# A change to a kernel

A Trainium2 kernel in raw Bass for eight cores. Each change is traced through the code before it is run; then its result is given, and at the end why.

## The inputs

From the reference program:

~~~python
D_MODEL = 2048
BATCH = 1
SEQ = 16384
DEPTH = 1
MIX_WIDTH = D_MODEL
A_HEAD_DIM = 128
A_WIDTH = MIX_WIDTH // 2
A_HEADS = A_WIDTH // A_HEAD_DIM
A_PATTERNS = ((128, 1), (512, 4), (2048, 16))
B_HEAD_DIM = 64
B_WIDTH = MIX_WIDTH - A_WIDTH
B_HEADS = B_WIDTH // B_HEAD_DIM
B_KV_HEADS = 2
B_GROUP = B_HEADS // B_KV_HEADS
B_KV_WIDTH = B_KV_HEADS * B_HEAD_DIM
B_WINDOW = 128
IN_WIDTH = 3 * A_WIDTH + B_WIDTH + 2 * B_KV_WIDTH
FF_MULTIPLE = 256
D_FF = ((8 * D_MODEL + 3 * FF_MULTIPLE - 1) // (3 * FF_MULTIPLE)) * FF_MULTIPLE
BLOCK = 128
ROPE_THETA = 10000.0
ALPHA = (2 * DEPTH) ** 0.25
BETA = (8 * DEPTH) ** -0.25
LN_EPS = 1e-5
RMS_EPS = 1e-6
kernel_name = "hymba_dilated_sinkswa_deepnorm_swiglu"
def setup_inputs(seed: int = 0) -> dict:
    key = jax.random.key(seed)
    ks = jax.random.split(key, 14)
    f32 = jnp.float32
    x = jax.random.normal(ks[0], (BATCH, SEQ, D_MODEL), f32)
    col_scale = jnp.asarray(np.concatenate([
        np.ones(2 * A_WIDTH, np.float32), np.full(A_WIDTH, BETA, np.float32),
        np.ones(B_WIDTH + B_KV_WIDTH, np.float32), np.full(B_KV_WIDTH, BETA, np.float32)]))
    w_in = jax.random.normal(ks[1], (DEPTH, D_MODEL, IN_WIDTH), f32) * (D_MODEL ** -0.5) * col_scale
    b_in = 0.02 * jax.random.normal(ks[2], (DEPTH, IN_WIDTH), f32)
    sinks = 0.5 * jax.random.normal(ks[3], (DEPTH, B_HEADS), f32)
    g_mix_a = 1.0 + 0.02 * jax.random.normal(ks[4], (DEPTH, A_WIDTH), f32)
    g_mix_b = 1.0 + 0.02 * jax.random.normal(ks[5], (DEPTH, B_WIDTH), f32)
    w_out = jax.random.normal(ks[6], (DEPTH, MIX_WIDTH, D_MODEL), f32) * (MIX_WIDTH ** -0.5) * BETA
    ln1_g = 1.0 + 0.02 * jax.random.normal(ks[7], (DEPTH, D_MODEL), f32)
    ln1_b = 0.02 * jax.random.normal(ks[8], (DEPTH, D_MODEL), f32)
    w_up = jax.random.normal(ks[9], (DEPTH, D_MODEL, 2 * D_FF), f32) * (D_MODEL ** -0.5) * BETA
    w_down = jax.random.normal(ks[10], (DEPTH, D_FF, D_MODEL), f32) * (D_FF ** -0.5) * BETA
    ln2_g = 1.0 + 0.02 * jax.random.normal(ks[11], (DEPTH, D_MODEL), f32)
    ln2_b = 0.02 * jax.random.normal(ks[12], (DEPTH, D_MODEL), f32)
    return {"x": x, "w_in": w_in, "b_in": b_in, "sinks": sinks, "g_mix_a": g_mix_a,
            "g_mix_b": g_mix_b, "w_out": w_out, "ln1_g": ln1_g, "ln1_b": ln1_b,
            "w_up": w_up, "w_down": w_down, "ln2_g": ln2_g, "ln2_b": ln2_b}
~~~

## The kernel

This version passes the check below. Parts that the changes do not touch are left out, as marked.

~~~python
import math
from contextlib import ExitStack
import numpy as np
import concourse.bass as bass
import concourse.mybir as mybir
from concourse.bass_utils import run_bass_kernel_spmd
F32 = mybir.dt.float32
BF16 = mybir.dt.bfloat16
AF = mybir.ActivationFunctionType
ALU = mybir.AluOpType
NCORES = 8
S = 16384
D = 2048
TOK = S // NCORES
KC = D // 128
DFF = 5632
FC = DFF // 128
# ... lines 18 to 21 left out
TS = 512
# ... lines 23 to 29 left out
    def wait_ge(self, sem, value):
        if value > self.passed.get(sem, 0):
            self.passed[sem] = value
            self.eng.wait_ge(sem, value)
# ... lines 34 to 43 left out
NO = {t: n for n, t in enumerate(TILES)}
# ... lines 45 to 57 left out
def slot_of(kind, a):
    if kind == "k0":
        return a, 1
    if kind in ("kh", "kb"):
        return 3, 2
    if kind in ("vh", "vb"):
        return 4, 2
    if kind == "q":
        return Q_SLOT[a]
    if kind == "k1":
        return K_SLOT[a]
    return (7 + a, 2 - a) if a < 2 else (a % 2, 5 + a // 2)
TOGETHER = (8, 9, 10, 11)
def bank_of(n):
    return 3 + n - 8 if n in TOGETHER else n % 2 if n < 168 else 1 - n % 2
def before_of(n):
    if n in TOGETHER:
        return -1
    return n - 6 if n in (12, 13) else n - 2 if n < 168 else 167
LEAD, STEPS_B = 25, 64
ATT_B = [0] * 104
for si_ in range(STEPS_B):
    ATT_B[LEAD + (si_ + 1) * (95 - LEAD) // STEPS_B - 1] += 1
FIRST_B = [sum(ATT_B[:k]) for k in range(105)]
def step_b(si):
    return si // 32, (si % 32) // 2, si % 2 == 0
SQ_B = [172 + j for j in range(8)]
SQ_A = [180 + j for j in range(8)]
SUM_A = [186 + j // 3 for j in range(8)]
SCALE_0 = [182, 183, 184, 185, 186, 186, 187, 187] + [190 + i // 2 for i in range(8)]
TOTALS_B, ROOT_B, ROOT_A = 180, 181, 189
CH_ORDER = list(range(8, 16)) + list(range(8))
SQ_STEP = {1: [2, 2, 3, 3, 4, 4, 5, 5], 0: [6, 6, 7, 7, 8, 8, 9, 9]}
ROOT_STEP = {1: 6, 0: 10}
# ... lines 92 to 97 stand in the diff
def build(debug=False):
    nc = bass.Bass("TRN2", target_bir_lowering=False)
    dt = nc.dram_tensor
    xT_d = dt("xT", [2, 4, 128, KC * 512], F32, kind="ExternalInput").ap()
    xres_d = dt("xres", [KC, 128, TOK], F32, kind="ExternalInput").ap()
    ropeA_d = dt("ropeA", [2, 4, 128, 1024], F32, kind="ExternalInput").ap()
    ropeB_d = dt("ropeB", [4, 128, 1024], F32, kind="ExternalInput").ap()
    ropeBh_d = dt("ropeBh", [128, 256], F32, kind="ExternalInput").ap()
    maskA_d = dt("maskA", [128, 12 * 512], F32, kind="ExternalInput").ap()
    maskB_d = dt("maskB", [128, 3 * 512], F32, kind="ExternalInput").ap()
    consts_d = dt("consts", [128, 4 * 128], F32, kind="ExternalInput").ap()
    win_d = dt("win", [NCH_IN, 128, KC * 128], F32, kind="ExternalInput").ap()
    wva_d = dt("wva", [2, 128, KC * 512], F32, kind="ExternalInput").ap()
    bin_d = dt("bin", [128, NCH_IN], F32, kind="ExternalInput").ap()
    bva_d = dt("bva", [128, 1024], F32, kind="ExternalInput").ap()
    wout_d = dt("wout", [KC, 128, KC * 128], F32, kind="ExternalInput").ap()
    wup_d = dt("wup", [FC, 128, KC * 256], F32, kind="ExternalInput").ap()
    wdn_d = dt("wdn", [KC, 128, FC * 128], F32, kind="ExternalInput").ap()
    gmix_d = dt("gmix", [128, KC], F32, kind="ExternalInput").ap()
    lnp_d = dt("lnp", [128, 4 * KC], F32, kind="ExternalInput").ap()
    sinks_d = dt("sinks", [128, 8], F32, kind="ExternalInput").ap()
    outT_d = dt("outT", [KC, 128, TOK], F32, kind="ExternalOutput").ap()
    kvs_d = dt("kvs", [8, 128, 2 * TOK], BF16, kind="Internal").ap()
    vn_d = dt("vn", [8, 2 * TOK, 128], BF16, kind="Internal").ap()
    ys_d = dt("ys", [KC, 128, TOK], BF16, kind="Internal").ap()
    z_d = dt("zs", [KC, 128, 2 * TS], F32, kind="Internal").ap()
    x1s_d = dt("x1s", [KC, 128, TOK], F32, kind="Internal").ap()
    stack = ExitStack()
    with stack:
        ARENA_EL = 106400
        arena = stack.enter_context(nc.sbuf_tensor("arena", [128, ARENA_EL], BF16))
        PB = [stack.enter_context(nc.psum_tensor("pb%d" % i, [128, 512], F32)) for i in range(7)]
        PT = stack.enter_context(nc.psum_tensor("pt", [128, 1024], BF16))
        banks = [PB[i][:, :] for i in range(7)] + [PT[:, :].bitcast(F32)]
        def sem(name):
            return stack.enter_context(nc.semaphore(name))
# ... lines 134 to 148 left out
        IDENT, PERMA, PERMB, ONES = (cst[:, i * 128:(i + 1) * 128] for i in range(4))
# ... lines 150 to 190 left out
        vnat = take(17 * 128, BF16)
# ... lines 192 to 223 left out
        tmp1 = at(o_ab, TS, F32)
# ... lines 225 to 234 left out
        sq1 = take(TS, F32)
# ... lines 236 to 264 left out
        vt_full, vt_copied, gmix_set, esink_set = sem("vt_full"), sem("vt_copied"), sem("gmix_set"), sem("esink_set")
# ... lines 266 to 274 left out
        fin_dve, fin_act, ln1_dve, x_set = (sem(n) for n in ("fin_dve", "fin_act", "ln1_dve", "x_set"))
        m_full, copy_set, comb_set, us_set = (sem(n) for n in ("m_full", "copy_set", "comb_set", "us_set"))
        xs_dve, xs_pool, gate_set, h_set = (sem(n) for n in ("xs_dve", "xs_pool", "gate_set", "h_set"))
        dn_full, r_set, zz_set, zsq_set, acc_set = (sem(n) for n in ("dn_full", "r_set", "zz_set", "zsq_set", "acc_set"))
        cast_set, tot_full, ln2_dve, ln2_act, ln2_pool, mc_set = (
            sem(n) for n in ("cast_set", "tot_full", "ln2_dve", "ln2_act", "ln2_pool", "mc_set"))
# ... lines 281 to 306 left out
        OA, LA = [banks[5], banks[1]], banks[6]
# ... lines 308 to 345 left out
        def pe_tile(n):
# ... lines 347 to 356 left out
            if kind in VALUES:
# ... lines 358 to 365 left out
                for kc in range(KC):
                    ins = nc.tensor.matmul(pb, x_cols(half, tt, kc, s0, s0 + 128), w[:, kc * 512:(kc + 1) * 512],
                                           start=(kc == 0), stop=(kc == KC - 1))
                ins.then_inc(acc_full, 1)
            else:
                s, load = slot_of(kind, a)
                w = wsl[s]
                pe.wait_ge(w_in[s], 16 * load)
                for kc in range(KC):
                    if kind in ("kh", "vh"):
                        o, x = pb[:, 0:128].rearrange("p (a b) -> p a b", a=4), halo_x[:, :, kc, 480:512]
                    elif kind == "k0":
                        if kc % 8 == 0:
                            pe.wait_ge(xh_in[b][kc // 8], 16)
                        if kc == 8 and a == 0 and after_turn:
                            pe_turn(n - 1)
                            after_turn = False
                        o, x = pb, x_cols(0, b, kc, 0, 512)
                    else:
                        pe.wait_ge(xo_in[b], 16)
                        o, x = pb, x_cols(1, b, kc, 0, 512)
                    ins = nc.tensor.matmul(o, w[:, kc * 128:(kc + 1) * 128], x, start=(kc == 0), stop=(kc == KC - 1))
                ins.then_inc(acc_full, 1)
            if after_turn:
                pe_turn(n - 1)
        def pe_tiles_together():
            for half in range(2):
                pe.wait_ge(xh_in[1][half], 16)
                for n in TOGETHER:
                    kind, a, b = TILES[n]
                    s, load = slot_of(kind, a)
                    if half == 0:
                        pe.wait_ge(w_in[s], 16 * load)
                    for kc in range(8 * half, 8 * half + 8):
                        ins = nc.tensor.matmul(banks[bank_of(n)], wsl[s][:, kc * 128:(kc + 1) * 128],
                                               x_cols(0, b, kc, 0, 512), start=(kc == 0), stop=(kc == KC - 1))
                    if half == 1:
                        ins.then_inc(acc_full, 1)
                        if n > TOGETHER[0]:
# ... lines 405 to 419 stand in the diff
            kb = qb - 1 if prev else qb
            qv = q4[g].rearrange("p (a w) -> p a w", w=512)
            pe.wait_ge(rope_dve, 3 * TURN_NO[NO["q", 4 * g + 3, 3]])
            pe.wait_ge(vt_copied, 3)
            for e in range(2):
                s = 2 * si + e
                lo, hi = 64 * e, 64 * e + 64
                kk = kbh[lo:hi, :] if kb < 0 else kTB[lo:hi, 128 * kb:128 * kb + 128]
                if s >= 3:
                    pe.wait_ge(sb_exp, s - 2)
                nc.tensor.matmul(sB[s % 3].rearrange("p (a w) -> p a w", w=32), kk, qv[lo:hi, :, 32 * qb:32 * qb + 32],
                                 start=True, stop=True).then_inc(sb_full, 1)
        def pe_value_b(si):
            g, qb, prev = step_b(si)
            kb = qb - 1 if prev else qb
            pe.wait_ge(sb_mask, 2 * si + 2)
            if prev and si >= 2:
                pe.wait_ge(lb_sum, si // 2)
                pe.wait_ge(yb_set, si // 2)
            for e in range(2):
                v0 = (kb + 1) * 128 + 64 * e
                nc.tensor.matmul(PB[5][64 * e:64 * e + 64, :], vnat[:, v0:v0 + 64], pb4[(2 * si + e) % 4],
                                 start=prev, stop=not prev, skip_group_check=True)
            for e in range(2):
                ins = nc.tensor.matmul(PB[6][64 * e:64 * e + 64, :], ONES[:, 0:64], pb4[(2 * si + e) % 4],
                                       start=prev, stop=not prev, skip_group_check=True)
            ins.then_inc(ob_full, 1)
        def pe_query(r, lo, hi):
            h, k = r // 4, r % 4
            s, load = slot_of("qa", h)
            if lo == 0:
                pe.wait_ge(w_in[s], 16 * load)
                if r == 0:
                    pe.wait_ge(acc_act, ACT_NO[166])
# ... lines 454 to 459 left out
            for kc in range(lo, hi):
                ins = nc.tensor.matmul(QA[r % 2], wsl[s][:, kc * 128:(kc + 1) * 128], x_cols(1, k, kc, 0, 512),
                                       start=(kc == 0), stop=(kc == KC - 1))
            if hi == KC:
                ins.then_inc(q_full, 1)
        def pe_score_a(u):
# ... lines 466 to 478 left out
            for j, (keys, vi, o, n, where) in enumerate(segs):
                q = qa[r % 2][:, 128 * where[1]:128 * where[1] + 128] if where[0] == "a" else query_view(qr[r % 3], where, n)
                ins = nc.tensor.matmul(sA[u % 3][:, o:o + n], keys, q, start=(j == 0), stop=(j == len(segs) - 1),
                                       skip_group_check=True)
            ins.then_inc(sa_full, 1)
        def pe_value_a(u):
            r, i = u // 6, u % 6
            h = r // 4
            ob, p_ = OA[r % 2], pba[i]
# ... lines 488 to 497 left out
            for j, (keys, vi, o, n, where) in enumerate(segs):
                ins = nc.tensor.matmul(query_view(ob, where, n), v_[:, vi * 128:(vi + 1) * 128], p_[:, o:o + n],
                                       start=(i == 0 and j == 0), stop=(i == 5 and j == len(segs) - 1), skip_group_check=True)
            ins.then_inc(pv_full, 1)
        def pe_sums_a(r):
# ... lines 503 to 507 left out
            for j in range(3):
                ins = nc.tensor.matmul(LA, ONES, psum[r % 2][j], start=(j == 0), stop=(j == 2))
            ins.then_inc(l_full, 1)
        def pe_square_sum(t, j):
# ... lines 512 to 519 left out
            src = kT[0][:, 512 * (j % 8):512 * (j % 8) + 512] if t == 0 else rq[j % 2]
            nc.tensor.matmul(pb, ONES, src, start=(j % 8 == 0), stop=(j % 8 == 7)).then_inc(ss_full, 1)
# ... lines 522 to 560 left out
        def pe_out_part(t, n, lo, hi, begins, ends):
# ... lines 562 to 572 left out
            for kc in range(lo, hi):
                ins = nc.tensor.matmul(out_bank(k), wo[n][:, kc * 128:(kc + 1) * 128], yt[t % 2][kc],
                                       start=(begins and kc == lo), stop=(ends and kc == hi - 1))
            if ends:
                ins.then_inc(o_full, 1)
        def pe_up(g, j):
# ... lines 579 to 616 left out
            for kc in range(8):
                ins = nc.tensor.matmul(pb, w[:, kc * 128:(kc + 1) * 128], x[:, kc * TS:(kc + 1) * TS],
                                       start=(j < 4 and kc == 0), stop=(j > 2 and kc == 7), skip_group_check=True)
            ins.then_inc(m_full, 1)
        def pe_totals(c):
# ... lines 622 to 624 left out
            if c >= 2:
                pe.wait_ge(ln2_dve, 64)
            nc.tensor.matmul(s0, ONES, accb[0], start=True, stop=True)
            nc.tensor.matmul(s1, ONES, accb[1], start=True, stop=True).then_inc(tot_full, 1)
        def pe_down(p, i, n, h, lo, hi):
# ... lines 630 to 640 left out
            for fc in range(lo, hi):
                ins = nc.tensor.matmul(banks[i % 3], w[:, fc * 128:(fc + 1) * 128], hrow[fc][:, h * TS:(h + 1) * TS],
                                       start=(fc == 0), stop=(fc == FC - 1), skip_group_check=True)
            if hi == FC:
                ins.then_inc(dn_full, 1)
        def pe_program():
# ... lines 647 to 721 left out
            for i, (n, h) in enumerate(TAIL):
# ... lines 723 to 729 left out
        def act_evict(n):
# ... lines 731 to 733 left out
            src = banks[bank_of(n)][:, 0:w]
# ... lines 735 to 744 left out
            nc.scalar.activation(out=dst, in_=like(src, dst), func=AF.Identity, bias=binb[:, ch:ch + 1],
# ... lines 746 to 823 left out
        def act_finish(c, scratch, part=None):
            mu, vr = norm_banks(c)
            if part != 1:
                act.wait_ge(fin_dve, 2 * c + 1)
                nc.scalar.activation(out=scratch, in_=mu, func=AF.Square).then_inc(fin_act, 1)
            if part == 0:
                return
            act.wait_ge(fin_dve, 2 * c + 2)
            nc.scalar.activation(out=vr, in_=vr, func=AF.Ln, bias=LN_EPS, scale=1.0).then_inc(fin_act, 1)
            act.wait_ge(fin_act, 3 * c + 2)
            nc.scalar.activation(out=vr, in_=vr, func=AF.Exp, scale=-0.5).then_inc(fin_act, 1)
# ... lines 835 to 846 left out
        def act_up_copy(g, i):
            src, dst = ((banks[0], c22[g % 2]), (banks[1], m2s), (banks[2], c11))[i]
# ... lines 849 to 860 left out
            nc.scalar.copy(out=dst, in_=src).then_inc(copy_set, 1)
# ... lines 862 to 883 left out
        def zz_of(p, n, h):
            if p == 0:
                return zr[(2 * n + h) % 4]
            return zr[n] if h == 0 else zx[n]
        def acc_no(j):
            return 60 * (j // 32) + 2 * max(j % 32 - 1, 0)
        def zsq_no(j):
            return 34 * (j // 32) + (2 * (j % 32 + 1) if j % 32 < 2 else j % 32 + 3)
        def act_sum_squares(p, j, n, h):
            z = zz_of(p, n, h)
            act.wait_ge(zz_set, j + 1)
            if n == 0:
                if p == 0:
                    act.wait_ge(st_full, 16)
                    act.wait_ge(sc_set, 64)
                else:
                    act.wait_ge(cast_set, 4)
                nc.scalar.copy(out=acc[h][0], in_=z).then_inc(zsq_set, 1)
                nc.scalar.activation(out=acc[h][1], in_=z, func=AF.Square).then_inc(zsq_set, 1)
                return
            if p == 0:
                q = sg[j % 2]
                act.wait_ge(h_set, 88)
                if n > 1:
                    act.wait_ge(acc_set, acc_no(j - 2))
            else:
                q = sq1
                act.wait_ge(fin_dve, 12)
                act.wait_ge(acc_set, acc_no(j - 1))
            nc.scalar.activation(out=q, in_=z, func=AF.Square).then_inc(zsq_set, 1)
        def act_ln2(m):
            h, n = m // 16, m % 16
            t, z = h, wk[m % 4]
            act.wait_ge(ln2_dve, 2 * m + 2)
            nc.scalar.activation(out=z, in_=z, func=AF.Identity, bias=lnp[:, 3, n:n + 1],
                                 scale=lnp[:, 2, n:n + 1]).then_inc(ln2_act, 1)
            act.wait_ge(ln2_act, m + 1)
            nc.scalar.dma_start(out=outT_d[n, :, t * TS:(t + 1) * TS], in_=z).then_inc(wk_out[m % 4], 16)
        def act_tail_copies(h):
            act.wait_ge(fin_act, 3 * (6 + h) + 3)
            act.wait_ge(dn_full, 62)
            for i in range(2):
# ... lines 926 to 935 stand in the diff
            for n in range(32):
                act_evict(n)
            act.wait_ge(small_in, 64)
            nc.scalar.activation(out=esink, in_=esink, func=AF.Exp).then_inc(esink_set, 1)
            act_evict(NO["kh", 0, 0])
            act_evict(NO["vh", 0, 0])
            for k in range(104):
                if TILES[HALO + k][0] not in VALUES:
                    act_evict(HALO + k)
                for si in range(FIRST_B[k], FIRST_B[k + 1]):
                    act_exp_b(si)
                    if si and si % 2 == 0:
                        act_inverse_b(si // 2 - 1)
                if FIRST_B[k + 1] == STEPS_B and ATT_B[k]:
                    act_inverse_b(31)
            for u in range(200):
                if u == 0:
                    act_query_a(0)
                if u < 192:
                    act_exp_a(u)
                if u >= 6 and u % 6 == 4 and u < 192:
                    act_inverse_a(u // 6 - 1)
                if u % 6 == 5 and u < 186:
                    act_query_a(u // 6 + 1)
                if u == 195:
                    act_inverse_a(31)
                for j in range(8):
                    if SQ_B[j] == u:
                        act_square(0, j)
                if u == ROOT_B:
                    act_root(0, 1)
                for j in range(8):
                    if SQ_A[j] == u:
                        act_square(0, 8 + j)
                if u == ROOT_A:
                    act_root(0, 0)
            for t in range(NT):
                for n in range(KC):
                    act_stats(16 * t + n)
                    if t and n in (2, 3):
                        act_finish(t - 1, sq1, n - 2)
                    for g in (1, 0):
                        for j in range(8):
                            if t + 1 < NT and SQ_STEP[g][j] == n:
                                act_square(t + 1, 8 * (1 - g) + j)
                        if t + 1 < NT and ROOT_STEP[g] == n:
                            act_root(t + 1, g)
                    for i in range(KC):
                        if t and LN1_STEP[t - 1][i] == n:
                            act_ln1(t - 1, i)
            for f in range(FC):
                act_up_copy(f, 0)
                if f == 0:
                    act_finish(3, sq1)
                act_up_copy(f, 1)
                act_up_copy(f, 2)
                act_silu(f, 0)
                act_silu(f, 1)
                if f < KC:
                    act_ln1(3, f)
            for i in range(32):
                n, h = i // 2, i % 2
                act_residual(i)
                act_sum_squares(0, i, n, h)
                nc.scalar.dma_start(out=z_d[n, :, h * TS:(h + 1) * TS], in_=zz_of(0, n, h)).then_inc(zd_out[i % 4], 16)
                if i < 16:
                    act_reload(2 * i)
                    act_reload(2 * i + 1)
# ... lines 1004 to 1012 stand in the diff
                    act_ln2(f - 1)
            for i, (n, h) in enumerate(TAIL):
                if i < 29:
                    act_residual(32 + i)
                if i == 29:
                    for j in range(29, 32):
                        act_residual(32 + j)
                    act_finish(6, tmp1)
# ... lines 1021 to 1035 stand in the diff
            kind, a, b = TILES[n]
            r = TURN_NO[n] - 1
            w = 128 if kind == "kh" else 512
            a_, b_, p_, q_ = t1[r % 2][:, 0:w], t2[:, 0:w], pre[r % 2][:, 0:w], turn_bank(n)[:, 0:w]
            if kind == "kh":
                tab = ropeBh
                dve.wait_ge(small_in, 64)
            elif kind in ("kb", "q"):
                tab = ropeB[b]
                dve.wait_ge(ropeB_in[b], 16)
            else:
                tab = ropeA[b]
                dve.wait_ge(ropeA_in[b], 16 if kind == "k0" else 32)
            if n >= 168:
                dve.wait_ge(q_dve, 4)
            dve.wait_ge(acc_act, ACT_NO[n])
            nc.vector.tensor_tensor(out=a_, in0=p_, in1=tab[:, 0:w], op=ALU.mult).then_inc(rope_dve, 1)
            dve.wait_ge(rot_full, r + 1)
            dve.wait_ge(rope_dve, 3 * r)
            nc.vector.tensor_tensor(out=b_, in0=q_, in1=tab[:, w:2 * w], op=ALU.mult).then_inc(rope_dve, 1)
            if kind == "k0":
                c = 8 * b + a
                dve.wait_ge(k0_out[c // 4 % 4], 64 * (c // 16))
            elif kind == "k1":
                c = 32 + 4 * a + b
                dve.wait_ge(o_out[c // 4 % 2], 64 * (c // 8))
            dst = turned_to(n)
            dve.wait_ge(rope_dve, 3 * r + 2)
            nc.vector.tensor_tensor(out=dst, in0=like(a_, dst), in1=like(b_, dst), op=ALU.add).then_inc(rope_dve, 1)
        def dve_value(n):
            kind, g, m = TILES[n]
            c = 16 * g + m
            if kind == "v0":
                dst = spill_v[c % 12]
                dve.wait_ge(v0_out[c // 4 % 3], 64 * (c // 12))
# ... lines 1071 to 1086 left out
        def dve_sums_b(b):
# ... lines 1088 to 1091 left out
            nc.vector.tensor_tensor(out=l_.rearrange("p (j q) -> p j q", j=4), in0=PB[6][:].rearrange("p (j q) -> p j q", j=4),
                                    in1=sink, op=ALU.add).then_inc(lb_sum, 1)
        def dve_finish_b(b):
# ... lines 1095 to 1097 left out
            nc.vector.tensor_tensor(out=yv, in0=PB[5][:].rearrange("p (a w) -> p a w", w=32),
# ... lines 1099 to 1124 left out
        def dve_turn_k(h, c):
# ... lines 1126 to 1130 left out
            src = kT[h % 2]
            if c == 0:
                nc.vector.tensor_copy(out=k1[h % 2][:, 0:128].rearrange("p (c i) -> p c i", c=4),
                                      in_=src[:, 0:TOK].rearrange("p (c w) -> p c w", c=4)[:, :, 480:512]).then_inc(k1_set, 1)
            nc.vector.tensor_copy(out=k1[h % 2][:, 128:].rearrange("p (b c i) -> p c b i", b=16, c=4)[:, c, :, :],
                                  in_=src[:, TOK + 512 * c:TOK + 512 * c + 512].rearrange("p (b i) -> p b i",
# ... lines 1137 to 1162 left out
        def dve_finish(c, scratch, part=None):
            mu, vr = norm_banks(c)
            if part != 1:
                if c < 3:
                    dve.wait_ge(zs_full, 2 * c + 1)
                elif c == 3:
                    dve.wait_ge(st_full, 16)
                else:
                    dve.wait_ge(tot_full, c - 3)
                nc.vector.tensor_scalar(out=mu, in0=mu, scalar1=1.0 / D, scalar2=None, op0=ALU.mult).then_inc(fin_dve, 1)
            if part == 0:
                return
            if c < 3:
                dve.wait_ge(zs_full, 2 * c + 2)
            elif c == 3:
                dve.wait_ge(st_full, 16)
            dve.wait_ge(fin_act, 3 * c + 1)
            nc.vector.scalar_tensor_tensor(out=vr, in0=vr, scalar=1.0 / D, in1=scratch, op0=ALU.mult,
                                           op1=ALU.subtract).then_inc(fin_dve, 1)
        def dve_ln1(t, n):
# ... lines 1183 to 1188 left out
            dve.wait_ge(fin_act, 3 * t + 3)
# ... lines 1190 to 1224 left out
        def dve_weights(g, i):
# ... lines 1226 to 1238 left out
            elif g == FC and i < 2:
                dve.wait_ge(acc_set, acc_no(30 + i))
# ... lines 1241 to 1248 left out
        def dve_x_sum(p, i, q):
            dst, x, y, op = (v if e == 3 else v[:, q * 1024:(q + 1) * 1024] for e, v in enumerate(x_sum(i)))
# ... lines 1251 to 1259 left out
        def dve_down(j, i, n, h):
            p, k = j // 32, 64 + j
            z = zz_of(p, n, h)
# ... lines 1263 to 1265 left out
                for s_ in range(4):
                    dve.wait_ge(zd_out[s_], 128)
            dve.wait_ge(r_set, j + 1)
            dve.wait_ge(dn_full, j + 1)
            if p == 0 and i >= 4:
                dve.wait_ge(zsq_set, zsq_no(j - 4))
                dve.wait_ge(acc_set, acc_no(j - 4))
            nc.vector.scalar_tensor_tensor(out=z, in0=xr[k % 4], scalar=ALPHA, in1=banks[i % 3], op0=ALU.mult,
                                           op1=ALU.add).then_inc(zz_set, 1)
            if n:
                q = sg[j % 2] if p == 0 else sq1
                dve.wait_ge(zz_set, j + 1)
                dve.wait_ge(zsq_set, zsq_no(j))
                nc.vector.tensor_tensor(out=acc[h][0], in0=acc[h][0], in1=z, op=ALU.add).then_inc(acc_set, 1)
                nc.vector.tensor_tensor(out=acc[h][1], in0=acc[h][1], in1=q, op=ALU.add).then_inc(acc_set, 1)
        def dve_cast(c):
            p, h = c // 2, c % 2
            i = [30, 31, 28, 31][c]
            dve.wait_ge(acc_set, acc_no(32 * p + i))
            if c:
                dve.wait_ge(tot_full, c)
            else:
                dve.wait_ge(ss_full, 64)
            if c == 3:
                dve.wait_ge(fin_dve, 14)
            for j in range(2):
                nc.vector.tensor_copy(out=accb[j], in_=acc[h][j]).then_inc(cast_set, 1)
        def dve_ln2(m):
            h, n = m // 16, m % 16
            mu, vr = stat_banks(h)
            z = wk[m % 4]
            dve.wait_ge(fin_act, 3 * (4 + h) + 3)
            dve.wait_ge(wk_in[m % 4], 16 * (8 + m // 4 + 1))
            nc.vector.tensor_tensor(out=z, in0=z, in1=mu, op=ALU.subtract).then_inc(ln2_dve, 1)
# ... lines 1300 to 1310 stand in the diff
        def dve_program():
            for n in range(HALO):
                if n and TILES[n - 1][0] in TURNED:
                    dve_turn(n - 1)
                if n == 48:
                    dve.wait_ge(small_in, 64)
                    nc.vector.tensor_scalar(out=gmix, in0=gmix, scalar1=32.0, scalar2=None, op0=ALU.mult).then_inc(gmix_set, 1)
                if TILES[n][0] in VALUES:
                    dve_value(n)
            for k in range(102):
                n = HALO + k
                if TILES[n - 1][0] in TURNED:
                    dve_turn(n - 1)
                if TILES[n][0] in VALUES:
                    dve_value(n)
                if k == 11:
# ... lines 1327 to 1333 stand in the diff
                    dve_mask_b(si)
                    if si and si % 2 == 0:
                        dve_finish_b(si // 2 - 1)
                if FIRST_B[k + 1] == STEPS_B and ATT_B[k]:
                    dve_sums_b(31)
                    dve_finish_b(31)
            dve_turn(167)
            for part in range(3):
                dve_query(0, part)
            for c in range(4):
                dve_turn_k(0, c)
            dve_turn(168)
            dve_turn(169)
            for u in range(200):
                r, i = u // 6, u % 6
                h, k = r // 4, r % 4
                if u < 192:
                    dve_mask_a(u)
                    if k >= 2 and i in (0, 2) and h + 1 < 8:
                        dve_turn_k(h + 1, 2 * (k - 2) + i // 2)
                    if i in (1, 3, 4) and r + 1 < 32:
                        dve_query(r + 1, (0, 0, 0, 1, 2)[i])
                    if i == 5 and r:
                        dve_product(r - 1)
                if u == 195:
                    dve_product(31)
                for j in range(16):
                    if SCALE_0[j] == u:
                        dve_scale(0, j)
            for t in range(NT):
                for n in range(KC):
                    dve_out(16 * t + n)
                    if t and n in (2, 3):
                        dve_finish(t - 1, sq1, n - 2)
# ... lines 1368 to 1372 left out
                    for i in range(8):
                        if t == NT - 1 and XS_STEP[i] == n:
                            dve_x_sum(0, 3 + i // 4, i % 4)
                    if t == NT - 1 and n in (13, 14):
                        dve_weights(0, n - 13)
            for i in range(2, 5):
                dve_weights(0, i)
            for g in range(FC):
                if g == 0:
                    dve_finish(3, sq1)
                for i in range(3):
                    dve_up(g, i)
                if g + 1 < FC:
                    dve_weights(g + 1, 0)
                dve_up(g, 3)
                if g < KC:
                    dve_ln1(3, g)
                dve_up(g, 4)
                dve_up(g, 5)
                dve_gate(g, 0)
                dve_gate(g, 1)
                if g + 1 < FC:
                    for i in range(1, 5):
                        dve_weights(g + 1, i)
            for i in range(32):
                if i == 31:
                    dve_cast(0)
                    dve_weights(FC, 0)
                dve_down(i, i, i // 2, i % 2)
                for q in range(20):
                    if XS_DOWN[q] == i:
                        dve_x_sum(1, (0, 3, 1, 2, 4)[q // 4], q % 4)
            for i in range(1, 5):
                dve_weights(FC, i)
# ... lines 1407 to 1417 stand in the diff
                if 1 <= g - FC <= 32:
                    dve_ln2(g - FC - 1)
                dve_up(g, 4)
                dve_up(g, 5)
                dve_gate(g, 0)
                dve_gate(g, 1)
                if g + 1 < 2 * FC:
                    for i in range(1, 5):
                        dve_weights(g + 1, i)
            for i, (n, h) in enumerate(TAIL):
                if i == 29:
                    dve_finish(6, tmp1)
                dve_down(32 + i, i, n, h)
# ... lines 1431 to 1446 stand in the diff
        def pool_y(t, lo, hi):
            dst = at(yt_o[t % 2] + lo * TS, (hi - lo) * TS, BF16).rearrange("p (c w) -> p c w", w=TS)
            nc.gpsimd.dma_start(out=dst, in_=ys_d[lo:hi, :, t * TS:(t + 1) * TS].rearrange("c p w -> p c w")).then_inc(y_in[2 * (t % 2) + (lo == 0)], 16)
        def pool_xh(tt, i):
            nc.gpsimd.dma_start(out=xh[tt][i], in_=xT_d[0, tt, :, i * KC * 256:(i + 1) * KC * 256]).then_inc(xh_in[tt][i], 16)
        def pool_rope_a(half, tt):
            nc.gpsimd.dma_start(out=ropeA[tt], in_=ropeA_d[half, tt]).then_inc(ropeA_in[tt], 16)
        def pool_xo(tt):
            nc.gpsimd.dma_start(out=xo[tt], in_=xT_d[1, tt]).then_inc(xo_in[tt], 16)
        def pool_sums_a(r, j):
            pool.wait_ge(sa_mask, 6 * r + 2 * j + 2)
            if r == 1 and j == 0:
                pool.wait_ge(rope_dve, 3 * TURN_NO[169])
                pool.wait_ge(rot_full, TURN_NO[169])
            elif r >= 2:
                pool.wait_ge(l_full, r - 1)
            dst, two = psum[r % 2][(0, 2, 1)[j]], p6[:, 1024 * j:1024 * j + 1024]
            if j == 1:
                pair, dst = two.rearrange("p (t a m) -> p t a m", t=2, a=4), by4(dst)
            else:
                w = 128 if j == 0 else 32
                pair, dst = two.rearrange("p (n t w) -> p t n w", t=2, w=w), dst.rearrange("p (n w) -> p n w", w=w)
            nc.gpsimd.tensor_tensor(out=dst, in0=pair[:, 0, :, :], in1=pair[:, 1, :, :], op=ALU.add).then_inc(ps_set, 1)
        WK_ALL = [16 * c for c in (22, 22, 21, 21)]
        def pool_x_sum(i, q):
            dst, x, y, op = x_sum(i)
            v = slice(q * 1024, (q + 1) * 1024)
            pool.wait_ge(x_set, 32)
            pool.wait_ge(ln1_dve, 64 if i == 0 else 72)
            if i == 2:
                pool.wait_ge(xs_pool, 4)
            nc.gpsimd.tensor_tensor(out=dst[:, v], in0=x[:, v], in1=y[:, v], op=op).then_inc(xs_pool, 1)
        def pool_z_sum(t, n):
            k = 16 * t + n
# ... lines 1481 to 1500 left out
        def pool_program():
# ... lines 1502 to 1618 left out
            pool.wait_ge(o_full, 64)
            for k in range(102):
                if k == 1:
                    pool.wait_ge(zs_set, 48)
                    pool.wait_ge(zs_full, 6)
                elif 2 <= k < 42:
                    pool.wait_ge(m_full, 7 * k + 3)
                    pool.wait_ge(us_set, 5 * k + 5)
                elif 42 <= k < 44:
                    pool.wait_ge(m_full, 7 * k + 3)
                    pool.wait_ge(us_set, 5 * k + 5)
                elif 44 <= k < 60:
                    pool.wait_ge(dn_full, 2 * (k - 44) + 2)
                elif k >= 60:
                    g = FC + k - 60
                    pool.wait_ge(m_full, 7 * g + 3)
                    pool.wait_ge(us_set, 5 * g + 5)
                if k < 42 or k >= 58:
                    f = k + 2 if k < 42 else k - 58
                    nc.gpsimd.dma_start(out=w2[k % 2][:, 0:2 * KC * 128], in_=wup_d[f]).then_inc(w2_in[k % 2], 16)
                else:
                    nc.gpsimd.dma_start(out=w2[k % 2], in_=wdn_d[k - 42]).then_inc(w2_in[k % 2], 16)
            for n in range(KC):
                if n < 2:
                    g = 2 * FC - 2 + n
                    pool.wait_ge(m_full, 7 * g + 3)
                    pool.wait_ge(us_set, 5 * g + 5)
                elif n == 2:
                    for s in range(4):
                        pool.wait_ge(wk_out[s], WK_ALL[s])
                    pool.wait_ge(m_full, 14 * FC)
                else:
                    pool.wait_ge(dn_full, 32 + 2 * (n - 3) + 2)
                nc.gpsimd.dma_start(out=w2[n % 3], in_=wdn_d[n]).then_inc(w2_in[n % 3], 16)
# ... lines 1653 to 1660 stand in the diff
        def sp_residual(k):
            if k in (64, 65, 66, 67, 96, 97, 98, 99):
                sp.wait_ge(h_set, 88 if k < 96 else 176)
                sp.wait_ge(m_full, 7 * FC * (1 if k < 96 else 2))
            if k >= 68:
                sp.wait_ge(zz_set, k - 64 - 3)
            elif k >= 4:
                sp.wait_ge(z_set, k - 3)
            if k < 64:
                src = xres_d[k % KC, :, k // KC * TS:(k // KC + 1) * TS]
            else:
                j = k - 64
                n, h = (j // 2, j % 2) if j < 32 else TAIL[j - 32]
                t = 2 * (j // 32) + h
                src = x1s_d[n, :, t * TS:(t + 1) * TS]
            nc.sync.dma_start(out=xr[k % 4], in_=src).then_inc(xr_in[k % 4], 16)
        def sp_keys(h):
            sp.wait_ge(o_out[h % 2], 64 * (5 + h // 2))
            if h == 1:
                sp.wait_ge(o_out[0], 512)
                sp.wait_ge(o_out[1], 512)
            if h >= 2:
                sp.wait_ge(sa_full, 24 * (h - 1))
                sp.wait_ge(k1_set, 5 * (h - 1))
            nc.sync.dma_start(out=kT[h % 2], in_=kvs_d[h]).then_inc(kT_in[h % 2], 16)
        def sp_values(h):
            if h >= 2:
                sp.wait_ge(pv_full, 24 * (h - 1))
            v3, src, done = vblk[h % 2].rearrange("p (b d) -> p b d", d=128), vn_d[h], v_in[h % 2]
            nc.sync.dma_start(out=v3[:, 17:33, :], in_=src[TOK:2 * TOK].rearrange("(b m) d -> m b d", m=128)).then_inc(done, 16)
            nc.sync.dma_start(out=v3[:, 33:37, :],
                              in_=src[0:TOK].rearrange("(k j m) d -> m k j d", k=4, j=4)[:, :, 3, :]).then_inc(done, 16)
            nc.sync.dma_start(out=v3[:, 37:69, :].rearrange("p (x a) d -> p x (a d)", a=4),
                              in_=src.rearrange("(x m a) d -> m x (a d)", m=128, a=4)).then_inc(done, 16)
            for c in range(4):
                nc.sync.dma_start(out=v3[32 * c:32 * c + 32, 0, :], in_=src[512 * c + 480:512 * c + 512, :]).then_inc(done, 16)
                nc.sync.dma_start(out=v3[32 * c:32 * c + 32, 1:17, :],
                                  in_=src[TOK + 512 * c:TOK + 512 * c + 512].rearrange("(b i) d -> i b d", i=32)).then_inc(done, 16)
# ... lines 1699 to 1706 left out
        def sp_store_values(n):
# ... lines 1708 to 1710 left out
            src = spill_o[c % 8] if half else spill_v[c % 12]
            sp.wait_ge(acc_val, VAL_NO[n])
            nc.sync.dma_start(out=vn_d[4 * g:4 * g + 4, r0:r0 + 128, :].rearrange("h p d -> p h d"),
                              in_=src.rearrange("p (h d) -> p h d", h=4)).then_inc(o_out[c // 4 % 2] if half else v0_out[c // 4 % 3], 16)
        def sp_program():
# ... lines 1716 to 1791 left out
            for h in range(2):
                for n in range(KC):
                    t = 2 + h
                    sp.wait_ge(ln2_act, 32 + 16 * h + n + 1)
                    nc.sync.dma_start(out=outT_d[n, :, t * TS:(t + 1) * TS], in_=zz_of(1, n, h)).then_inc(out_out, 16)
# ... lines 1797 to 1899 left out
        m.update(xT=xT, xres=xres, ropeA=con(rA), ropeB=con(rB), ropeBh=con(_rope_tables(tail, 64, 2)), maskA=ma, maskB=mb)
# ... lines 1901 to 1917 left out
~~~

## The check

Each version is built for the chip and then run in the instruction-level simulator with its race detector on. The run must end, and the outputs must be finite and agree with the reference within bounds. A version can fail by a data race, a semaphore race, a deadlock, NaN or inf, wrong values, a read of memory that it has not written, or a refusal by the build. The simulator fills memory that was never written with NaN and refuses most reads of bytes that still belong to an earlier tile. The race detector takes semaphore waits and drains, with what follows from them, as order. Queue order serves between TensorE's matmuls and transposes, except in the row-tile case below; on another engine it does not order a compute instruction's write after an earlier compute instruction's read, whatever the distance. It also counts as data races, when nothing orders them, two engines on one PSUM bank and 32-partition quadrant, reads included; two matmuls from different row tiles of one tiling mode into one bank and quadrant; and two Pool instructions in which different Q7 cores both read or both write the same 16 partitions, the cores being counted from each operand's start partition. A wait on an engine's compute instruction covers its earlier compute instructions. Most reads of SBUF or PSUM bytes last written under another tensor's name are refused, padding included.

## Change 1, to the kernel above

~~~diff
--- before.py
+++ after.py
@@ -92,6 +92,8 @@
 SCALE_STEP = [7 + i // 2 for i in range(8)] + [11 + i // 2 for i in range(8)]
 CUT = KC - 3
 TAIL = [(n, h) for n in range(CUT) for h in range(2)] + [(n, h) for h in range(2) for n in range(CUT, KC)]
+TAIL_POOL = ((1, 3, 5, 7, 9, 11, 13, 15), (2, 5, 8, 11, 14))
+TAIL_DVE = tuple(tuple(n for n in range(KC) if n not in p_) for p_ in TAIL_POOL)
 LN1_STEP = [[3 + i // 2 if i < 8 else i - 1 for i in range(16)]] * 2 + [[int(3.1 + i * 0.72) for i in range(16)]]
 XS_STEP = [12, 12, 13, 14, 14, 14, 15, 15]
 XS_DOWN = [17 + i // 2 for i in range(20)]
@@ -405,15 +407,17 @@
                             pe_turn(n - 1)
                     elif n == TOGETHER[0]:
                         pe_turn(n - 1)
+        def vt_bank(i):
+            return PB[6][:, :].bitcast(BF16) if i == 1 else PT
         def pe_turn_v():
             pe.wait_ge(acc_act, ACT_NO[NO["vb", 0, 3]])
             for i in range(3):
-                if i:
-                    pe.wait_ge(vt_copied, i)
+                if i == 2:
+                    pe.wait_ge(vt_copied, 1)
                 for j in range(min(8, 17 - 8 * i)):
                     b = 8 * i + j - 1
                     src = vbh if b < 0 else vTB[:, 128 * b:128 * b + 128]
-                    ins = nc.tensor.transpose(PT[:, j * 128:(j + 1) * 128], src, IDENT)
+                    ins = nc.tensor.transpose(vt_bank(i)[:, j * 128:(j + 1) * 128], src, IDENT)
                 ins.then_inc(vt_full, 1)
         def pe_score_b(si):
             g, qb, prev = step_b(si)
@@ -926,10 +930,10 @@
                 nc.scalar.copy(out=mc[h][i], in_=stat_banks(h)[i]).then_inc(mc_set, 1)
         def act_tail(h, n):
             z = zz_of(1, n, h)
-            if n % 3 == 2:
-                act.wait_ge(ln2_pool, 2 * (5 * h + n // 3 + 1))
-            else:
-                act.wait_ge(ln2_dve, 64 + 2 * (11 * h + n - n // 3) + 2)
+            if n in TAIL_POOL[h]:
+                act.wait_ge(ln2_pool, 2 * (h * len(TAIL_POOL[0]) + TAIL_POOL[h].index(n) + 1))
+            else:
+                act.wait_ge(ln2_dve, 64 + 2 * (h * len(TAIL_DVE[0]) + TAIL_DVE[h].index(n) + 1))
             nc.scalar.activation(out=z, in_=z, func=AF.Identity, bias=lnp[:, 3, n:n + 1],
                                  scale=lnp[:, 2, n:n + 1]).then_inc(ln2_act, 1)
         def act_program():
@@ -1004,9 +1008,11 @@
             for f in range(FC):
                 act_up_copy(FC + f, 0)
                 if f < 2:
-                    act_finish(4 + f, sq1)
+                    act_finish(4 + f, sq1, 0)
                 act_up_copy(FC + f, 1)
                 act_up_copy(FC + f, 2)
+                if f < 2:
+                    act_finish(4 + f, sq1, 1)
                 act_silu(FC + f, 0)
                 act_silu(FC + f, 1)
                 if 1 <= f <= 32:
@@ -1021,15 +1027,16 @@
                 act_sum_squares(1, 32 + i, n, h)
                 if i == 29:
                     act_tail_copies(0)
-                    for m in range(6):
+                    act_tail(0, 0)
+                if i == 30:
+                    for m in range(1, 8):
                         act_tail(0, m)
-                if i == 30:
-                    for m in range(6, 13):
-                        act_tail(0, m)
-            for m in range(13, 16):
+            for m in range(8, 11):
                 act_tail(0, m)
             act_finish(7, tmp1)
             act_tail_copies(1)
+            for m in range(11, 16):
+                act_tail(0, m)
             for m in range(16):
                 act_tail(1, m)
         def dve_turn(n):
@@ -1300,11 +1307,10 @@
             dve.wait_ge(ln2_dve, 2 * m + 1)
             nc.vector.tensor_tensor(out=z, in0=z, in1=vr, op=ALU.mult).then_inc(ln2_dve, 1)
         def dve_tail(h, n):
-            if n % 3 == 2:
-                return
             mu, vr = stat_banks(h)
-            z, k = zz_of(1, n, h), 64 + 2 * (11 * h + n - n // 3)
-            dve.wait_ge(mc_set, 2 * h + 2)
+            z, k = zz_of(1, n, h), 64 + 2 * (h * len(TAIL_DVE[0]) + TAIL_DVE[h].index(n))
+            dve.wait_ge(fin_act, 3 * (6 + h) + 3)
+            dve.wait_ge(acc_set, acc_no(32 + (28 if h == 0 else 31)))
             nc.vector.tensor_tensor(out=z, in0=z, in1=mu, op=ALU.subtract).then_inc(ln2_dve, 1)
             dve.wait_ge(ln2_dve, k + 1)
             nc.vector.tensor_tensor(out=z, in0=z, in1=vr, op=ALU.mult).then_inc(ln2_dve, 1)
@@ -1327,7 +1333,7 @@
                     for i in range(3):
                         w = min(8, 17 - 8 * i) * 128
                         dve.wait_ge(vt_full, i + 1)
-                        nc.vector.tensor_copy(out=vnat[:, i * 1024:i * 1024 + w], in_=PT[:, 0:w]).then_inc(vt_copied, 1)
+                        nc.vector.tensor_copy(out=vnat[:, i * 1024:i * 1024 + w], in_=vt_bank(i)[:, 0:w]).then_inc(vt_copied, 1)
                 for si in range(FIRST_B[k], FIRST_B[k + 1]):
                     if si and si % 2 == 0:
                         dve_sums_b(si // 2 - 1)
@@ -1407,11 +1413,12 @@
             for g in range(FC, 2 * FC):
                 if g == FC:
                     dve_cast(1)
-                    dve_finish(4, sq1)
-                if g == FC + 1:
-                    dve_finish(5, sq1)
+                if g < FC + 2:
+                    dve_finish(g - FC + 4, sq1, 0)
                 for i in range(3):
                     dve_up(g, i)
+                if g < FC + 2:
+                    dve_finish(g - FC + 4, sq1, 1)
                 if g + 1 < 2 * FC:
                     dve_weights(g + 1, 0)
                 dve_up(g, 3)
@@ -1431,16 +1438,18 @@
                 if i == 28:
                     dve_cast(2)
                 if i == 29:
-                    for m in range(6):
+                    for m in TAIL_DVE[0][0:1]:
                         dve_tail(0, m)
                 if i == 30:
-                    for m in range(6, 13):
+                    for m in TAIL_DVE[0][1:5]:
                         dve_tail(0, m)
             dve_cast(3)
-            for m in range(13, 16):
-                dve_tail(0, m)
-            dve_finish(7, tmp1)
-            for m in range(16):
+            dve_tail(0, TAIL_DVE[0][5])
+            dve_finish(7, tmp1, 0)
+            dve_tail(0, TAIL_DVE[0][6])
+            dve_finish(7, tmp1, 1)
+            dve_tail(0, TAIL_DVE[0][7])
+            for m in TAIL_DVE[1]:
                 dve_tail(1, m)
         def pool_w(ch, s):
             nc.gpsimd.dma_start(out=wsl[s], in_=win_d[ch]).then_inc(w_in[s], 16)
@@ -1653,8 +1662,8 @@
             for h in range(2):
                 pool.wait_ge(mc_set, 2 * h + 2)
                 pool.wait_ge(acc_set, acc_no(32 + (28 if h == 0 else 31)))
-                for n in range(2, KC, 3):
-                    z, c = zz_of(1, n, h), 2 * (5 * h + n // 3)
+                for j, n in enumerate(TAIL_POOL[h]):
+                    z, c = zz_of(1, n, h), 2 * (h * len(TAIL_POOL[0]) + j)
                     nc.gpsimd.tensor_tensor(out=z, in0=z, in1=mc[h][0], op=ALU.subtract).then_inc(ln2_pool, 1)
                     pool.wait_ge(ln2_pool, c + 1)
                     nc.gpsimd.tensor_tensor(out=z, in0=z, in1=mc[h][1], op=ALU.mult).then_inc(ln2_pool, 1)
~~~

### Trace

**Step 1. Hunks in order.**
- Constants: `TAIL_POOL`, `TAIL_DVE` split the last LayerNorm rows between two engines.
- `vt_bank`: the middle batch of value transposes goes to PB[6] viewed as BF16; the `vt_copied` waits shrink to one.
- `act_tail`: new counts on `ln2_pool` and `ln2_dve`.
- ACT, second up pass: `act_finish(4+f)` becomes parts 0 and 1.
- ACT tail: new order of `act_tail`, `act_finish(7)`, `act_tail_copies(1)`.
- `dve_tail`: the early return goes; `mc_set` gives way to `fin_act` and `acc_set` waits; new index.
- DVE vnat copies read `vt_bank(i)`.
- DVE second up pass: `dve_finish` split.
- DVE tail: new order, finish 7 split.
- Pool tail: iterates `TAIL_POOL[h]`.

**Step 2. Row split and counts.** `TAIL_POOL[0]` is the eight odd rows and `TAIL_DVE[0]` the eight even rows. `TAIL_POOL[1]` is (2,5,8,11,14) and `TAIL_DVE[1]` the other eleven. `dve_ln2` gives 32 × 2 = 64 increments beforehand. For h=0, n=0: k=64, the subtract brings 65, `wait_ge(ln2_dve, 65)`, the multiply brings 66; ACT waits 64+2·1=66. For h=0, n=14 (index 7): ACT waits 80. For h=1, n=0: k=64+16=80 and ACT waits 82; n=15 (index 10) waits 102, and the total is 64+16+22=102. Pool: h=0, n=1 gives 2, n=15 gives 16; h=1, n=2 gives 18, n=14 gives 26. Producers issue in that order, and every count agrees.

**Step 3. Value transposes.** Are the view and its size legal? PB[6] is [128,512] FP32, 2 KiB a partition, so 1024 BF16; j runs to 7, ending at column 1024, within one bank. A PE transpose writes its input dtype, and unit-step even runs that start on a 4-byte boundary land at their own addresses, as the Trainium skill's PSUM page states. The name stays pb6 under the bitcast.

Trips: i=0 writes PT and gives vt_full 1; i=1 writes PB[6] with no wait and gives 2; i=2 waits `vt_copied` ≥ 1, then rewrites PT columns 0–127 and gives 3. DVE copies PT at 1, PB[6] at 2, PT at 3. While DVE reads PT for i=0, PE is in PB[6]; while DVE reads PB[6], PE may be in PT. Different banks, so no collision there.

Earlier tenant of PB[6]: tile 11 (`bank_of` 3+11−8=6). Its ACT eviction precedes `acc_act ≥ ACT_NO[NO["vb",0,3]]`, which `pe_turn_v` awaits. Next tenant: `pe_value_b`, behind `pe_score_b`'s `pe.wait_ge(vt_copied, 3)`. `turn_bank` is left out, so whether some turn uses bank 6 at k=11 cannot be read here; PB[6] does carry the sums later while turns continue.

**Step 4. Split of finish 4 and 5.** Can it lock? DVE: finish part 0 (fin_dve 9), three `dve_up`, then part 1 waits fin_act 13. ACT: up copy 0, part 0 waits fin_dve 9 and gives fin_act 13, up copies 1 and 2, part 1 waits fin_dve 10. ACT's copies feeding the three `dve_up` do not sit behind part 1. For c=5, ACT's square into sq1 waits fin_dve 11, which DVE reaches after part 1 of c=4 has read sq1. That closes the overwrite as well.

**Step 5. Order of the tail.** Could ACT and DVE wait on each other? ACT reaches tail(0,10), needing ln2_dve 76 (DVE index 5). DVE issues index 5 before `dve_finish(7, tmp1, 0)`. ACT then takes `act_finish(7)`: the square waits fin_dve 15, which part 0 gives; DVE's index 6 needs nothing more from ACT; part 1 waits fin_act 22, given by the square. ACT's Ln waits fin_dve 16. Copies(1) wait fin_act 24 and dn_full 62, then tail(0,11..15) needs Pool h=0, which needs only mc_set 2. Pool h=1 needs mc_set 4, given by copies(1), ahead. No cycle. ACT's tail order stays (0,0..15) then (1,0..15), so SP's `ln2_act` counts hold.

**Step 6. The replaced wait in `dve_tail`.** The removed line is `dve.wait_ge(mc_set, 2 * h + 2)`. `mc_set` is raised by `nc.scalar.copy(out=mc[h][i], in_=stat_banks(h)[i]).then_inc(mc_set, 1)`. DVE does not read mc; it reads `mu, vr = stat_banks(h)`, the very PSUM banks that ACT copies. So the old wait kept DVE's reads behind ACT's reads. Does the new pair do so?

ACT at i=29, in order: residuals, `act_finish(6, tmp1)` (fin_act 19–21), `act_sum_squares(1, 61)`, then `act_tail_copies(0)`: waits fin_act 21 and dn_full 62, reads the mu bank, reads the vr bank, raising mc_set to 1 and 2.

DVE at i=29: `dve_finish(6)`, `dve_down(61)` (waits dn_full 62 and the square's zsq_set), then `dve_tail(0,0)`: waits fin_act 3·6+3=21 and `acc_no(60)`=60+2·27=114, then reads the mu bank and then the vr bank.

fin_act 21 comes from the Exp in finish 6, which precedes the copies on ACT. The zsq_set count awaited comes from the square just before the copies. `acc_set` is DVE's own. Thus every wait of DVE is met by ACT instructions before the copies. In the other direction, ACT's copies wait on fin_act 21 and dn_full 62 only, neither of which comes from `dve_tail`. So nothing orders the ACT read of the mu bank and the DVE subtract, in either direction.

**Step 7. Is read against read a fault here?** The check counts two engines on one PSUM bank and 32-partition quadrant, reads included. The PSUM page of the Trainium skill likewise reports that ScalarE-read with VectorE-read on one bank × quadrant raised PSUM_COLLISION on every execute. Both operands span 128 partitions of the same bank, so all quadrants overlap. A later middle trip, `dve_tail(0,2..8)` at i=30, has no `mc_set` wait either.

**Step 8. h=1.** `dve_tail(1,0)` waits fin_act 24 and acc_set 120. ACT runs `act_tail_copies(1)` straight after the Exp giving 24. Only own-engine work separates DVE's reads from ACT's copies, so the same conflict recurs.

**Step 9. Pool side.** Pool still waits mc_set and acc_set before touching z; its operands are SBUF. Odd rows of h=0 were last read by DVE's accumulate and ACT's square at or before j=60, covered by acc_set 114. Closed.

**Step 10. Weighing.** Counts, lock order and the transposes hold on the printed lines. The unordered reads of `stat_banks(h)` by ACT's copies and DVE's tail exist on every schedule, since no semaphore chain joins them, and they are met first at i=29 with h=0. The expected failure is a data race reported as a PSUM bank conflict between ScalarE and VectorE.

Verdict before the run: it fails with a data race (chance of passing: 5 in 100).

### Result

The version failed with a data race.

~~~text
PsumBankConflict: PSUM bank conflict (core 0): DVE READ(pb5) and the earlier Activation READ(pb5) both use PSUM bank 5, partitions 0-31, and nothing orders them: the earlier instruction is Activation instruction #1563 and engine DVE is only synchronized with Activation instructions through #1562.
Prior Instruction I-21146 : ACT TensorCopy out=[dt.float32@arena_set+33400:[[53200, 128], [1, 512]]] in=[dt.float32@pb5_set:[[512, 128], [1, 512]]]  update:S[mc_set]++1
Current Instruction I-26610 : DVE TensorTensor out=[dt.float32@arena_set+44408:[[53200, 128], [1, 512]]] in=[dt.float32@arena_set+44408:[[53200, 128], [1, 512]], dt.float32@pb5_set:[[512, 128], [1, 512]]] op=AluOpType.subtract  update:S[ln2_dve]++1
~~~

## Trying a fix

Step 6 found this fault: ACT #1563, the copy of pb5 that raises `mc_set`, is unordered with the DVE subtract reading pb5, since the DVE is synchronized only through #1562. `dve_tail` needs the `mc_set` wait again, which also mends step 8's h=1.

~~~diff
--- before.py
+++ after.py
@@ -1310,5 +1310,5 @@
             mu, vr = stat_banks(h)
             z, k = zz_of(1, n, h), 64 + 2 * (h * len(TAIL_DVE[0]) + TAIL_DVE[h].index(n))
-            dve.wait_ge(fin_act, 3 * (6 + h) + 3)
+            dve.wait_ge(mc_set, 2 * h + 2)
             dve.wait_ge(acc_set, acc_no(32 + (28 if h == 0 else 31)))
             nc.vector.tensor_tensor(out=z, in0=z, in1=mu, op=ALU.subtract).then_inc(ln2_dve, 1)
~~~

Both copies of half h now precede the DVE reads, and the copies wait on the same `fin_act` count, so the dropped wait stays implied. The risk is a lock: copies(1) need `act_tail(0, 10)` and finish 7, which the DVE serves before `dve_tail(1, 0)`, so none appears. Copies(1) now run before the Pool finishes h=0; separate `mc` buffers likely make that safe. A pass is expected. Chance of passing: 90 in 100.

The patched version passed the check.

The pass confirms that the restored `mc_set` wait cures the fault for both halves without undoing the rest; it was not run on a chip. It gives up VectorE starting a half's tail before ScalarE's copies end, an overlap that the kernel before the change lacked too. "Separate `mc` buffers" was a guess at left-out lines. The split finishes, PB[6] transposes and new tail order passed together and were not tested one by one.

## Why change 1 failed

Two engines may not read one PSUM bank and quadrant without an order between them: the stated check says so, and the Trainium skill's PSUM page reports the error on a chip. Before the change, `mc_set` protected these lines.

A chip could give wrong values if the two reads overlap in time: colliding readers mostly get wrong data, by that page. This kernel on a chip: not run.

The trace in hindsight. Step 6 decided it, and step 7 gave the read-against-read rule. Recounted: `fin_act` 21 and 24, `acc_no(60)` = 60 + 2·27 = 114, `acc_no(63)` = 60 + 2·30 = 120, `ln2_dve` 66, 76, 80, 82 and 102, `ln2_pool` 16, 18 and 26, `fin_dve` 9, 11, 15 and 16. One remark needs mending, and one needs a limit.

Step 5 says Pool's h=0 rows need only `mc_set` 2. Pool also waits for `acc_set` 114, and tail(0,12) and tail(0,14) need VectorE's rows, which adds no cycle. Step 7's trip at i=30 has no `mc_set` wait, yet it is no further conflict: `dve_down(62)` first waits for `zsq_set` 67, which `act_sum_squares(1, 62)` raises after the h=0 copies on ScalarE.

Step 3 left `turn_bank` open and leaned on `ACT_NO`, both in left-out lines. The patched version keeps the PB[6] transposes, the split finishes and the new tail order, so the simulator finds no fault in them together. Step 8's h=1 conflict has the same cause, and the restored wait removes it too.

To carry over. When a wait is swapped for one on an earlier producer, list every other engine that reads or writes the same PSUM bank and quadrants in between: the old semaphore may have ordered two readers, not only a writer and its reader.
